# A change to a kernel

A Trainium2 kernel in raw Bass. Each change is traced through the code before it is run; then its result is given, and at the end why.

## The inputs

From the reference program:

~~~python
D_MODEL = 1024
BATCH = 1
SEQ = 512
DEPTH = 2
N_META = 16
GRID_W = 64
Q_BLOCK = 128
HEAD_DIM = 64
A_HEADS = D_MODEL // 256
A_VDIM = 2 * HEAD_DIM
B_HEADS = D_MODEL // 128
B_KV_HEADS = 2
C_HEADS = D_MODEL // 64
C_KV_HEADS = 2
WINDOW = 128
D_FF = 4 * D_MODEL
REL_BUCKETS = 32
REL_MAX_DIST = 128
REL_HEADS = A_HEADS + C_HEADS
ROPE_THETA = 10000.0
ROPE_AXIS_DIM = HEAD_DIM // 2
EPS = 1e-6
NEG_INF = -1e30
N_EVEN = (DEPTH + 1) // 2
N_ODD = DEPTH // 2
A_Q = A_HEADS * 2 * HEAD_DIM
A_K = A_HEADS * 2 * HEAD_DIM
A_V = A_HEADS * A_VDIM
B_Q = B_HEADS * HEAD_DIM
B_K = B_KV_HEADS * HEAD_DIM
B_V = B_KV_HEADS * HEAD_DIM
EVEN_SPLITS = (A_Q, A_Q + A_K, A_Q + A_K + A_V, A_Q + A_K + A_V + B_Q, A_Q + A_K + A_V + B_Q + B_K)
EVEN_IN = A_Q + A_K + A_V + B_Q + B_K + B_V
EVEN_MIX = A_HEADS * A_VDIM + B_HEADS * HEAD_DIM
C_Q = C_HEADS * HEAD_DIM
C_K = C_KV_HEADS * HEAD_DIM
ODD_SPLITS = (C_Q, C_Q + C_K)
ODD_IN = C_Q + 2 * C_K
ODD_MIX = C_HEADS * HEAD_DIM
def setup_inputs(seed=0):
    out = dict(first_inputs(seed))
    for name, value in second_inputs(seed + 1).items():
        if name != "x":
            out[name + "_2"] = value
    return out
def setup_inputs(seed=0):
    import zlib
    import numpy as np
    out = dict(_drawn_inputs(seed))
    spreads = {}
    factors = {'qk_norm': 8.0,
     'sinks': 8.0,
     'g_mix_2': 3.339,
     'a_re_2': 200.0,
     'a_im_2': 77.696,
     'log_dt_2': 95.704,
     'b_re_2': 148.32,
     'b_im_2': 155.528,
     'c_re_2': 154.752,
     'c_im_2': 137.104,
     'g_ffn_2': 3.1}
    for name, (base, spread) in spreads.items():
        noise = np.random.default_rng([zlib.crc32(name.encode()), seed]).standard_normal(out[name].shape)
        drawn = base * np.exp(spread * noise) if base else spread * noise
        out[name] = __import__('jax').numpy.asarray(drawn.astype(out[name].dtype))
    for name, factor in factors.items():
        out[name] = (out[name] * factor).astype(out[name].dtype)
    return out
~~~

## The kernel

This version passes the check below. Parts that the changes do not touch are left out, as marked.

~~~python
from contextlib import ExitStack, contextmanager
import math
import numpy as np
import concourse.bass as bass
from concourse import mybir
F32 = mybir.dt.float32
F32R = mybir.dt.float32r
I32 = mybir.dt.int32
ALU = mybir.AluOpType
ACT = mybir.ActivationFunctionType
AX_X = mybir.AxisListType.X
ds = bass.ds
P = 128
D_MODEL = 1024
SEQ = 512
# ... lines 16 to 19 left out
DT = D_MODEL // P
EPS = 1e-6
NEG = -1e30
MLP_HALF = 16
# ... lines 24 to 30 stand in the diff
ON_POOL = (P3, P4)
# ... lines 32 to 38 stand in the diff
WARM = 8
BIAS_W = 928
# ... lines 41 to 52 left out
SUPER = 8
# ... lines 54 to 92 left out
    def __init__(self, eng, sems, split=False):
        self.split = split
        self.eng, self.sems, self.n, self.i, self.per = eng, sems, {}, None, {}
    def at(self, name, back=0):
        v = self.n.get(name, 0) - back
        assert v > 0, name
        if self.i is None or not self.per.get(name, 0):
            return v
        v = self.i * self.per[name] + v
        if self.split:
            v = self.eng.to_reg(v)
            self.eng.wait_ge(self.sems[name], 1)
        return v
    def due(self, name, back=0):
        return self.n.get(name, 0) > back
    def up(self, name, by=1):
        self.saw(name, by)
        return by
    def saw(self, name, by=1):
        self.n[name] = self.n.get(name, 0) + by
    @contextmanager
    def loop(self, turns, per):
        before = dict(self.n)
# ... lines 116 to 135 left out
    def __init__(self, name, step, steps, body, peel=0, tail=0, order=None, **more):
        self.order = order
        self.name, self.step, self.steps, self.body, self.peel = name, step, steps, body, peel
        units = {len(t) for t in step}
        self.count = steps * sum(len(t) for t in step)
# ... lines 141 to 144 left out
        self.tiles, self.units = len(step) * body, units.pop()
# ... lines 146 to 148 left out
        at = self.peel * self.body
# ... lines 150 to 159 left out
            emit(at + n, 1)
class Quad:
# ... lines 162 to 167 stand in the diff
            self.block = {"B22": old["B11"], "B12": old["T1"], "B11": old["T2"], "B21": old["B22"],
                          "T2": old["T3"], "T3": old["T4"]}
# ... lines 170 to 172 left out
        for role in ("B22", "B12", "B11", "B21"):
            loaded[self.block[role]] += 16
        self.loaded = {role: loaded[self.block[role]] for role in ("B22", "B12", "B11", "B21")}
        self.sum = {role: 4 * g + n for n, role in enumerate(("T3", "T1", "T2", "T4"), 1)}
        own = [i for i in range(7) if i not in ON_POOL]
        self.low = {i: len(x) * g + n for x in (own, ON_POOL) for n, i in enumerate(x, 1)}
    def done(self, i):
        return 7 * self.g + i + 1
# ... lines 181 to 190 left out
        self.done = []
def transposed_blocks_program(nc, a, out):
# ... lines 193 to 197 left out
    w_down = [kview(a["w_down"][i]) for i in range(2)]
    w_in_2, w_attn_proj = kview(a["w_in_2"][0]), kview(a["w_attn_proj_2"][0])
    w_glu_a, w_glu_b, w_out_2 = kview(a["w_glu_a_2"][0]), kview(a["w_glu_b_2"][0]), kview(a["w_out_2"][0])
    w_gate, w_ffn_up, w_ffn_down = (kview(a[n][0]) for n in ("w_ffn_gate_2", "w_ffn_up_2", "w_ffn_down_2"))
    w_ple_gate, w_ple_proj = kview(a["w_ple_gate_2"][0]), kview(a["w_ple_proj_2"][0])
    def part_up(x, tiles):
        return Projection(f"up1{x}", [[(w_up[1], x * PART_TILES * P, 0, 8, "hn2")]], tiles, 4, peel=tiles // 4,
                          hidden_full=1, hidden_hi=1, hidden_lo=1)
    def mlp_up(i, half):
        return Projection(f"up{i}{half}", [[(w_up[i], half * MLP_HALF * P, 0, 8, "hn")]], MLP_HALF, 4, peel=4, hidden_full=1, hidden_hi=1, hidden_lo=1)
    def mlp_down(i, half):
        more = dict(h_hi=1, h_lo=1, square=1, sumsq=1) if half else {}
        k0 = half * MLP_HALF
        return Projection(f"down{i}{half}", [[(w_down[i], 0, k0, 8, "mid"), (w_down[i], 0, k0 + 8, 8, "mid")]], DT, 2,
                          peel=4 if i == half == 0 else 1, **more)
# ... lines 213 to 219 stand in the diff
                         order=[12, 13, 14, 15, 16, 17, 8, 9, 10, 11, 0, 4, 1, 5, 2, 6, 3])
    even_last = Projection("even_last", [[(w_in_even, 0, 0, 8, "hn")]], 1, 1, order=[7])
    even_out = Projection("even_out", [[(w_out_even, 0, 0, 8, "mix")]], DT, 4, peel=1, **prep)
# ... lines 223 to 244 left out
    middle = Projection("middle", mid_step, 1, 1)
    SPREAD_AT, at = {}, 0
    for n in (5, 6, 7):
        for kind, count in (("gate_ssm", 2), ("glu_a", 1), ("glu_b", 1)):
            SPREAD_AT[kind, n] = range(at, at + count)
            at += count
    out_2 = Projection("out_2", [[(w_out_2, 0, 0, 8, "mixed")]], DT, 4, peel=1, **prep)
# ... lines 252 to 260 stand in the diff
                 Projection("ple_gates1", [[(w_ple_gate, 0, 0, 8, "hn2")]], 3, 3, order=[4, 5, 6])]
    ple_last = Projection("ple_last", [[(w_ple_gate, 0, 0, 8, "hn2")]], 1, 1, order=[7])
    order = [even_in, even_last, even_out]
# ... lines 264 to 273 stand in the diff
        def sb(stack, name, shape, dt=F32):
            return stack.enter_context(nc.sbuf_tensor(name, shape, dt))[tuple(slice(None) for _ in shape)]
        h = sb(ctx, "h", [P, DT, LEN])
        raw = sb(ctx, "raw", [P, 4, 8, P])
        w_hi = sb(ctx, "w_hi", [P, 2, 8, P], F32R)
        w_lo = sb(ctx, "w_lo", [P, 2, 8, P], F32R)
        ident = sb(ctx, "ident", [P, P])
# ... lines 281 to 285 left out
        with ExitStack() as s:
            third_hi = sb(s, "third_hi", [P, PART_PAIRS, P], F32R)
            third_lo = sb(s, "third_lo", [P, PART_PAIRS, P], F32R)
# ... lines 289 to 301 left out
            hr_hi = sb(s, "hr_hi", [P, DT, SEQ], F32R)
            hr_lo = sb(s, "hr_lo", [P, DT, SEQ], F32R)
# ... lines 304 to 367 left out
            pair_sums = sb(s, "pair_sums", [P, 4, SEQ // 2])
            blocks = sb(s, "blocks", [P, 6, PART_PAIRS, P])
            hid_2 = sb(s, "hid_2", [P, 2, 2, SEQ])
# ... lines 371 to 424 left out
        sel_r, = over(AT_SCAN + 7 * SEQ, ("sel_r", [P, 4, P], F32R))
        y_in, = over(AT_U + 4 * SEQ, ("y_in", [P, 2, 2 * SEQ]))
# ... lines 427 to 441 stand in the diff
        ops_ = [ctx.enter_context(nc.psum_tensor(f"ops{b}", [P, 512], F32))[:, :] for b in range(2)]
        bias_d = nc.dram_tensor("bias_d", [20, N_REL], F32).ap()
# ... lines 444 to 451 left out
        sems = {n: ctx.enter_context(nc.semaphore(n)) for n in (
            "raw0", "raw1", "raw2", "raw3",
            "hi", "lo",
            "unit_used",
            "full0", "full1",
            "stored0", "stored1",
# ... lines 458 to 475 left out
        block = ctx.enter_context(nc.Block())
        rstd_tok = stat[:, 0, 0:4]
        no_sums = stat[:, 1, 0:2]
        LATE = (DT - 1) * P
        def token_half(n):
            return slice(SEQ // 2 * n, SEQ // 2 * n + SEQ // 2)
        def tile(buf, m):
            return buf[:, m, :] if isinstance(m, int) else buf[:, ds(m, 1), :].rearrange("p a n -> p (a n)")
# ... lines 484 to 487 left out
        acc1 = [t[:, LEAD:LEAD + LEN] for t in flat]
        acc2 = [t[:, 0, :] for t in acc]
        def real(t):
# ... lines 491 to 505 stand in the diff
            r = (1, 4, 16)[g]
            return t if g == 0 else t.rearrange("p (i r) -> p r i", r=r)
# ... lines 508 to 512 left out
        class Pair:
            joint = False
            split = 0
            def turned_metas(self, bank):
                first, n = (1 if self.differ else 0), (1 if self.differ or self.joint else 2)
# ... lines 518 to 576 left out
        A_METAS.tiles = [[N_META + P * k for k in range(4)]] * 2
# ... lines 578 to 582 left out
        A_METAS.blocks = [(slice(32 * hd, 32 * hd + 32), slice(hd % 2 * P, hd % 2 * P + P)) for hd in range(4)]
        A_METAS.mixed = [x[:, 0:4, SEQ:LEN] for x in (mix_e_hi, mix_e_lo)]
        A_METAS.part = lambda x: x.rearrange("p (h m) -> p h m", m=32)[:, :, 0:N_META]
# ... lines 586 to 609 left out
        B_METAS.tiles = [[P * k for k in range(4)]] * 2
# ... lines 611 to 614 left out
        B_METAS.part = lambda x: x.rearrange("p (v c) -> p v c", v=2)[:, :, 0:32].rearrange(
            "p v (j m) -> p v j m", j=2)
# ... lines 617 to 626 left out
        C_PAIRS, WINDOWS, at = [], [], 0
# ... lines 628 to 667 left out
        def result(T, kind=""):
            b = take(T, kind)
            T.saw(f"{kind}full{b}")
            return b
        def others(T, kind=""):
# ... lines 673 to 677 left out
        def _(sp):
            T = start(sp)
            def load(dst, src, name):
                sp.dma_start(dst, src).then_inc(sems[name], T.up(name, 16))
# ... lines 682 to 781 left out
            def load_blocks(q):
                old = q.before
                for role in ("B22", "B12", "B11", "B21"):
                    if old and role == "B22":
                        sp.wait_ge(sems["product_lo"], old.low[P1])
                        sp.wait_ge(sems["weight_sum"], old.sum["T1"])
                    elif old and role == "B12":
                        sp.wait_ge(sems["product_lo"], old.low[P5])
                        sp.wait_ge(sems["weight_sum"], old.sum["T2"])
                    elif old and role == "B11":
                        sp.wait_ge(sems["product_lo"], old.low[P6])
                        sp.wait_ge(sems["weight_sum"], old.sum["T4"])
# ... lines 794 to 800 stand in the diff
                    if q.part == part:
                        load_blocks(q)
            for part, pj in enumerate(up_parts):
# ... lines 804 to 817 left out
            def ends_load(ri):
                for k in (0, 1):
                    if ri == 0:
                        T.saw(f"ends_out{k}", 4 * 16)
                        sp.wait_ge(sems[f"ends_out{k}"], T.at(f"ends_out{k}"))
                load(ends_w[:, ri].rearrange("p a b -> p (a b)"), ends_d[ri], "tab_in")
# ... lines 824 to 835 stand in the diff
            units(ple_last)
# ... lines 837 to 842 left out
        def _(pool):
            T = start(pool)
            def low(slot, part):
                T.saw("hi")
                pool.wait_ge(sems["hi"], T.at("hi"))
                nc.gpsimd.tensor_tensor(w_lo[:, part], raw[:, slot], w_hi[:, part].bitcast(F32),
                                              ALU.subtract).then_inc(sems["lo"], T.up("lo"))
# ... lines 850 to 860 left out
            def normalise(pairs, place):
                for s, p in enumerate(pairs, place):
# ... lines 863 to 865 left out
                    S = probs_1[0:p.nq, (s + LAG) % RING, 0, 0:p.width]
# ... lines 867 to 897 left out
            def product_low(q, i):
                hi, lo = weights_of(q, i)
                pool.wait_ge(sems["product_hi"], q.done(i))
                nc.gpsimd.tensor_tensor(lo, block_of(q, PRODUCTS[i][0]), hi.bitcast(F32), ALU.subtract).then_inc(
                    sems["product_lo_pool"], 1)
# ... lines 903 to 912 left out
        def _(pe):
            T = start(pe)
            mm = nc.tensor.matmul
            def open_(kind=""):
                b = take(T, kind)
                if T.due(f"{kind}stored{b}"):
                    pe.wait_ge(sems[f"{kind}stored{b}"], T.at(f"{kind}stored{b}"))
                return b
            def close(ins, b, kind=""):
                ins.then_inc(sems[f"{kind}full{b}"], T.up(f"{kind}full{b}"))
                T.saw(f"{kind}stored{b}")
# ... lines 924 to 1083 left out
            def transposes(kind, pairs):
                b = open_(kind)
                for out, x, k in pairs:
                    t = (tps if kind == "t_" else ops_)[b]
                    ins = nc.tensor.transpose(out(t), x, ident[k:k + x.shape[0], k:k + x.shape[0]])
                close(ins, b, kind)
# ... lines 1090 to 1206 left out
            first_tiles = [open_("t_") for _ in range(2)]
# ... lines 1208 to 1322 left out
            def mlp():
# ... lines 1324 to 1326 left out
                project(by_name["up00"], None, H_LO, first_stats, turns)
                project(by_name["down00"], None, ("hidden_lo", MLP_HALF), None, tables)
# ... lines 1329 to 1341 stand in the diff
                    return (ops_[0] if i in (P5, P3) else tps[0] if i == P2 else tps[1])[:, 0:SEQ // 2]
                def open_product(q, i):
                    old = q.before
                    pe.wait_ge(sems["product_hi"], q.done(i))
                    if i == P1 and old and old.before:
                        pe.wait_ge(sems["product_kept"], old.before.done(P7))
                    if i == P2 and old:
                        pe.wait_ge(sems["product_kept"], old.done(P2))
                    if i == P5 and old:
                        pe.wait_ge(sems["product_kept"], old.done(P3))
                    if i == P6:
                        pe.wait_ge(sems["product_kept"], q.done(P1))
                    if i == P3:
                        pe.wait_ge(sems["product_kept"], q.done(P5))
                    if i == P4 and old:
                        pe.wait_ge(sems["product_kept"], old.done(P4))
                    if i == P7:
                        pe.wait_ge(sems["product_kept"], q.done(P6))
                def high(q, i, ks):
                    hi, form = weights_of(q, i)[0], PRODUCTS[i][1]
                    opens = i in (P1, P2, P5, P4)
                    for k in ks:
                        if q.first and i in (P1, P2, P5):
                            ready(i, k)
                        mm(region(q, i), hi[:, k, :], form_hi[:, form, k, :], start=opens and k == 0, stop=False,
                           skip_group_check=not opens)
                        mm(region(q, i), hi[:, k, :], form_lo[:, form, k, :], start=False, stop=False,
                           skip_group_check=not opens)
                def low(q, i, ks):
                    lo, form = weights_of(q, i)[1], PRODUCTS[i][1]
                    opens = i in (P1, P2, P5, P4)
# ... lines 1373 to 1389 stand in the diff
                    whole(q, P1)
                    if q.first:
# ... lines 1392 to 1395 left out
                        for i in (P2, P5):
                            high(q, i, rest)
# ... lines 1398 to 1403 stand in the diff
            project(odd_kv, None, H_LO, first_stats)
            project(odd_q, None, after={0: lambda: value_tokens(qkv_o, 9)})
# ... lines 1406 to 1547 left out
            def both_stats():
# ... lines 1549 to 1554 left out
                b = open_("o_")
                close(mm(ops_[b][:], ones[:], real(sumsq), start=True, stop=True), b, "o_")
# ... lines 1557 to 1573 stand in the diff
                for n in range(4):
                    b = open_() if n % 2 == 0 else b
                    for k in range(2):
                        ins = three(acc[b][:, n % 2, :], part, 2 * n + k, p_hi[:, k, :], p_lo[:, k, :], k == 0, k == 1)
                    if n % 2:
                        close(ins, b)
            def turn_result(k):
                T.saw("result")
                pe.wait_ge(sems["result"], T.at("result"))
                transposes("t_", [(lambda t, q=q: t[:, q * P:(q + 1) * P],
                                   out_t[:, k, q * P:(q + 1) * P], 0) for q in range(4)])
            def gate(k):
# ... lines 1586 to 1637 left out
        def _(act):
# ... lines 1639 to 1660 left out
                    act.wait_ge(sems["product"], held[n])
# ... lines 1662 to 1701 left out
            def stored(b):
                act.wait_ge(sems[f"stored{b}"], T.at(f"stored{b}"))
# ... lines 1704 to 1715 left out
                    sems["h_hi"], T.up("h_hi"))
# ... lines 1717 to 1869 left out
                fn(hn_hi[:, k, :], h[:, k, :], ACT.Copy, scale=gains[:, k:k + 1]).then_inc(sems["h_hi"], T.up("h_hi"))
# ... lines 1871 to 1978 left out
                        fn(x, x, ACT.Square).then_inc(sems["hidden_full"], T.up("hidden_full"))
                        act.wait_ge(sems["hidden_full"], T.at("hidden_full"))
                        fn(tile(mid_hi, m), x, ACT.Copy).then_inc(sems["hidden_hi"], T.up("hidden_hi"))
# ... lines 1982 to 1988 left out
            def product_high(q, i):
                role = PRODUCTS[i][0]
                if role in q.loaded:
                    act.wait_ge(sems[f"block{q.block[role]}"], q.loaded[role])
                else:
                    act.wait_ge(sems["weight_sum"], q.sum[role])
                if q.place(i) >= 3:
                    act.wait_ge(sems["product"], q.done(i) - 3)
                elif q.place(i):
                    wait_last()
                elif q.before:
# ... lines 2000 to 2006 stand in the diff
                    fn(form_hi[:, 1:3, m // 2, :], pair[:, 1, :].rearrange("p (h n) -> p h n", h=2), ACT.Copy).then_inc(
                        sems["hidden_hi"], T.up("hidden_hi"))
# ... lines 2009 to 2028 stand in the diff
                        x = pair_mlp[:, m % 2, :]
# ... lines 2030 to 2032 left out
                        fn(x, x, ACT.Square).then_inc(sems["hidden_full"], T.up("hidden_full"))
                        act.wait_ge(sems["hidden_full"], T.at("hidden_full"))
# ... lines 2035 to 2041 left out
                    fn(x, x, ACT.Square).then_inc(sems["hidden_full"], T.up("hidden_full"))
                    act.wait_ge(sems["hidden_full"], T.at("hidden_full"))
                    fn(mr_hi[:, m, :], x, ACT.Copy).then_inc(sems["hidden_hi"], T.up("hidden_hi"))
# ... lines 2045 to 2147 left out
            def group_exponentials(n):
                g, hd = GROUPS_HEADS[n]
                total = lse_at(1, g)
                for b, prev in enumerate(group_keys(n)):
# ... lines 2152 to 2154 left out
                    S = probs_2[:, b, 0:wide(b, prev)]
# ... lines 2156 to 2213 left out
            def middle_tile(m, s, t, b):
# ... lines 2215 to 2257 left out
                    fn(G[:, 0, :], G[:, 0, :], ACT.Sigmoid).then_inc(sems["gate"], T.up("gate"))
# ... lines 2259 to 2287 left out
                if kind == "attn":
                    T.saw("gated")
                    act.wait_ge(sems["gated"], T.at("gated"))
# ... lines 2291 to 2331 stand in the diff
                T.unit += 1
                for n in range(2):
# ... lines 2334 to 2353 left out
                    sems["result"], T.up("result"))
# ... lines 2355 to 2363 left out
                    sems["gate"], T.up("gate"))
# ... lines 2365 to 2378 left out
            act.wait_ge(sems["done"], T.at("done"))
        @block.vector
        def _(dve):
# ... lines 2382 to 2386 left out
            def project(pj, duty=None, own=()):
                def emit(m0, n):
                    for s in range(n):
                        for t, tl in enumerate(pj.step):
                            for u in range(len(tl)):
                                T.saw("hi")
                                T.saw("lo")
                                if u:
                                    T.saw("unit_used")
                            b = take(T, "")
                            T.saw(f"full{b}")
                            if t in own:
                                T.saw(f"stored{b}")
                            duty(m0 + s, s, t, b)
                pj.run(T, emit)
            def store(ins, b):
                ins.then_inc(sems[f"stored{b}"], T.up(f"stored{b}"))
# ... lines 2404 to 2407 left out
                    dve.wait_ge(sems["h_hi"], T.at("h_hi"))
# ... lines 2409 to 2411 left out
                                                     sems["h_lo"], T.up("h_lo"))
# ... lines 2413 to 2467 left out
            def attend(pairs, last_unit):
# ... lines 2469 to 2495 left out
                def shares(s):
                    p = pairs[s]
                    st = stat[0:p.nq, (s + LAG) % RING]
                    if not p.differ:
# ... lines 2500 to 2506 left out
                        S = probs_1[0:p.nq, (s + LAG) % RING, 1, 0:p.width]
# ... lines 2508 to 2582 left out
                dve.wait_ge(sems["h_hi"], T.at("h_hi"))
                v.scalar_tensor_tensor(hn_lo[:, k, :], h[:, k, :], gains[:, k:k + 1], hn_hi[:, k, :].bitcast(F32),
                                       ALU.mult, ALU.subtract).then_inc(sems["h_lo"], T.up("h_lo"))
# ... lines 2586 to 2638 left out
                dve.wait_ge(sems["t_stored0"], T.at("t_stored0"))
                dve.wait_ge(sems["t_stored1"], T.at("t_stored1"))
# ... lines 2641 to 2725 left out
                dve.wait_ge(sems["t_stored0"], T.at("t_stored0"))
                dve.wait_ge(sems["t_stored1"], T.at("t_stored1"))
# ... lines 2728 to 2936 left out
                        dve.wait_ge(sems["hidden_hi"], T.at("hidden_hi"))
                        v.tensor_tensor(tile(mid_lo, m), x, tile(mid_hi, m).bitcast(F32), ALU.subtract).then_inc(
                            sems["hidden_lo"], T.up("hidden_lo"))
# ... lines 2940 to 2961 left out
                    dve.wait_ge(sems["weight_sum"], q.sum["T1"])
                    x, y = "B22", "T1"
                else:
                    dve.wait_ge(sems["weight_sum"], q.sum["T2"])
                    x, y = "B21", "T2"
                v.tensor_tensor(block_of(q, role), block_of(q, x), block_of(q, y), ALU.subtract).then_inc(
                    sems["weight_sum"], 1)
            def product_low(q, i):
                hi, lo = weights_of(q, i)
                dve.wait_ge(sems["product_hi"], q.done(i))
                v.tensor_tensor(lo, block_of(q, PRODUCTS[i][0]), hi.bitcast(F32), ALU.subtract).then_inc(
                    sems["product_lo"], 1)
            def keep(q, i):
# ... lines 2975 to 2980 left out
                dve.wait_ge(sems["product"], q.done(i))
                if i == P2:
                    dve.wait_ge(sems["product_kept"], q.done(P1))
                elif i == P3:
                    dve.wait_ge(sems["product_kept"], q.done(P6))
                elif i == P7:
# ... lines 2987 to 2993 stand in the diff
                a11, a21 = pair[:, 0, token_half(0)], pair[:, 0, token_half(1)]
                a12, a22 = pair[:, 1, token_half(0)], pair[:, 1, token_half(1)]
                s1, s2, s3, s4 = (pair_sums[:, n, :] for n in range(4))
                v.tensor_tensor(s1, a21, a22, ALU.add).then_inc(sems["dve"], T.up("dve"))
                v.tensor_tensor(s3, a11, a21, ALU.subtract).then_inc(sems["dve"], T.up("dve"))
                dve.wait_ge(sems["dve"], T.at("dve", 1))
                step(v.tensor_tensor(s2, s1, a11, ALU.subtract))
                v.tensor_tensor(s4, a12, s2, ALU.subtract).then_inc(sems["pair_sums"], 1)
            def low_inner(pair, m):
                j = m // 2
                dve.wait_ge(sems["hidden_hi"], T.at("hidden_hi"))
                if m % 2:
                    v.tensor_tensor(form_lo[:, 1:3, j, :], pair[:, 1, :].rearrange("p (h n) -> p h n", h=2),
                                    form_hi[:, 1:3, j, :].bitcast(F32), ALU.subtract).then_inc(
                                        sems["hidden_lo"], T.up("hidden_lo"))
# ... lines 3009 to 3026 stand in the diff
                    then = None if q.last else QUADS[q.g + 1]
                    keep(q, P6)
                    if then:
# ... lines 3030 to 3035 stand in the diff
                    keep(q, P4)
# ... lines 3037 to 3042 stand in the diff
                    def hidden(m, s, t, b):
                        x = pair_mlp[:, m % 2, :]
                        dve.wait_ge(sems[f"full{b}"], T.at(f"full{b}"))
# ... lines 3046 to 3051 left out
                            dve.wait_ge(sems["hidden_full"], T.at("hidden_full"))
# ... lines 3053 to 3115 left out
            def scan():
                S = state[:, :, :, 1:].rearrange("p r j (c i) -> p r j c i", i=SUPER)
# ... lines 3118 to 3429 left out
            def gated_inner(G, t, b):
                if t == 0:
                    dve.wait_ge(sems[f"full{b}"], T.at(f"full{b}"))
                    store(v.tensor_tensor(G[:, 0, :], acc2[b], real(rstd), ALU.mult), b)
                    return
                T.saw("gate")
                dve.wait_ge(sems["gate"], T.at("gate"))
                v.tensor_tensor(G[:, 1, :], G[:, 1, :], G[:, 0, :], ALU.mult).then_inc(
                    sems["hidden_full"], T.up("hidden_full"))
                dve.wait_ge(sems[f"full{b}"], T.at(f"full{b}"))
                dve.wait_ge(sems["hidden_full"], T.at("hidden_full"))
                store(v.tensor_tensor(G[:, 0, :], acc2[b], real(rstd), ALU.mult), b)
                dve.wait_ge(sems[f"stored{b}"], T.at(f"stored{b}"))
# ... lines 3443 to 3496 stand in the diff
                dve.wait_ge(sems[f"t_full{b}"], T.at(f"t_full{b}"))
                v.tensor_copy(out_sb[:, :, k * P:(k + 1) * P], tps[b].rearrange("p (q c) -> p q c", q=4)).then_inc(
                    sems[f"t_stored{b}"], T.up(f"t_stored{b}"))
# ... lines 3500 to 3561 left out
~~~

## The check

Each version is built for the chip and then run in the instruction-level simulator with its race detector on. The run must end, and the outputs must be finite and agree with the reference within bounds. A version can fail by a data race, a semaphore race, a deadlock, NaN or inf, wrong values, a read of memory that it has not written, or a refusal by the build. The simulator fills memory that was never written with NaN and refuses most reads of bytes that still belong to an earlier tile.

## Change 1, to the kernel above

~~~diff
--- before.py
+++ after.py
@@ -24,7 +24,9 @@
 PART_TILES = 12
 PART_PAIRS = PART_TILES // 2
 MLP_PARTS = 2
-N_PARTS = MLP_PARTS + 1
+PART_SIZES = (PART_TILES, PART_TILES, 10, PART_TILES)
+N_PARTS = len(PART_SIZES)
+FFN_PART, LAST_PART = MLP_PARTS, MLP_PARTS + 1
 LAST_TILES = 32 - MLP_PARTS * PART_TILES
 PRODUCTS = (("B11", 0), ("B21", 1), ("T1", 3), ("T2", 4), ("B22", 6), ("T4", 2), ("T3", 5))
 P1, P2, P5, P6, P3, P4, P7 = range(7)
@@ -32,7 +34,6 @@
 D_FF = 4096
 FFN = 2816
 FFN_TILES = FFN // P
-FFN_LEFT = FFN_TILES - PART_TILES
 REL = 527
 N_REL = 2 * REL + 1
 REL_PART = -(-N_REL // 4)
@@ -162,6 +163,7 @@
     def __init__(self, g, before, loaded):
         self.g, self.before = g, before
         self.part, self.n = divmod(2 * g, DT)
+        self.pairs = PART_SIZES[self.part] // 2
         self.first, self.last = g % (DT // 2) == 0, g % (DT // 2) == DT // 2 - 1
         if before:
             old = before.block
@@ -213,7 +215,8 @@
     up_parts = [part_up(x, PART_TILES) for x in range(MLP_PARTS)]
     last_up = part_up(MLP_PARTS, LAST_TILES)
     last_down = Projection("last_down", [[(w_down[1], 0, MLP_PARTS * PART_TILES, LAST_TILES, "mr")]], DT, 4, peel=2)
-    ROWS_OF = [(w_down[1], x * PART_TILES) for x in range(MLP_PARTS)] + [(w_ffn_down, 0)]
+    ROWS_OF = [(w_down[1], x * PART_TILES) for x in range(MLP_PARTS)] + [(w_ffn_down, 0), (w_ffn_down, PART_SIZES[FFN_PART])]
+    FIRST_PAIR = [sum(PART_SIZES[:n]) // 2 for n in range(N_PARTS + 1)]
     QUADS = quads()
     prep = dict(h_hi=1, h_lo=1, square=1, sumsq=1)
     even_in = Projection("even_in", [[(w_in_even, 0, 0, 8, "hn")]], 17, 4, peel=4,
@@ -252,9 +255,8 @@
     def part_ffn(name, first, tiles):
         return Projection(name, [[(w_gate, first * P, 0, 8, "hn2")], [(w_ffn_up, first * P, 0, 8, "hn2")]], tiles, 2,
                           peel=tiles // 2)
-    ffn_in, ffn_rest = part_ffn("ffn_in", 0, PART_TILES), part_ffn("ffn_rest", PART_TILES, FFN_LEFT)
-    ffn_down = Projection("ffn_down", [[(w_ffn_down, 0, PART_TILES, FFN_LEFT // 2, "ffn"),
-                                        (w_ffn_down, 0, PART_TILES + FFN_LEFT // 2, FFN_LEFT // 2, "ffn")]], DT, 4, peel=2)
+    ffn_in = part_ffn("ffn_in", 0, PART_SIZES[FFN_PART])
+    ffn_rest = part_ffn("ffn_rest", PART_SIZES[FFN_PART], PART_SIZES[LAST_PART])
     ple_values = [Projection(f"ple_values{x}", [[(w_ple_proj, 0, 0, 2, "p", *(w_ple_proj[:, :, n * P:] for n in (1, 2, 3)))]],
                              1, 1, order=[4 * x]) for x in range(2)]
     ple_gates = [Projection("ple_gates0", [[(w_ple_gate, 0, 0, 8, "hn2")]], 4, 4, order=[0, 1, 2, 3]),
@@ -264,10 +266,10 @@
     for half in range(2):
         order += [mlp_up(0, half), mlp_down(0, half)]
     order += [odd_kv, odd_q, odd_last, odd_out]
-    order += up_parts + [last_up, last_down, middle, out_2, ffn_in, ffn_rest, ffn_down, ple_values[0], ple_gates[0], ple_values[1], ple_gates[1], ple_last]
+    order += up_parts + [last_up, last_down, middle, out_2, ffn_in, ffn_rest, ple_values[0], ple_gates[0], ple_values[1], ple_gates[1], ple_last]
     by_name = {x.name: x for x in order}
     N_UNITS = sum(x.count for x in order)
-    BEHIND = [sum(x.count for x in order[:order.index(pj) + 1]) for pj in up_parts + [ffn_in]]
+    BEHIND = [sum(x.count for x in order[:order.index(pj) + 1]) for pj in up_parts + [ffn_in, ffn_rest]]
     loads = [len(u) - 4 for x in order for _ in range(x.steps) for t in x.step for u in t]
     ctx = ExitStack()
     with ctx:
@@ -427,15 +429,15 @@
         mix_ssm, = over(AT_U, ("mix_ssm", [P, DT, SEQ]))
         lse, = over(AT_U + DT * SEQ, ("lse", [P, 2, 4, 32]))
         with ExitStack() as s:
-            ffn_hi = sb(s, "ffn_hi", [P, FFN_LEFT, SEQ], F32R)
-            ffn_lo = sb(s, "ffn_lo", [P, FFN_LEFT, SEQ], F32R)
+            sb(s, "pad_p", [P, 2 * 7 * PART_PAIRS * SEQ // 2])
             p_in = sb(s, "p_in", [P, 4, 256])
+            sb(s, "pad_b", [P, 6 * PART_PAIRS * P])
             p_hi = sb(s, "p_hi", [P, 2, SEQ], F32R)
             p_lo = sb(s, "p_lo", [P, 2, SEQ], F32R)
-            values_2 = sb(s, "values_2", [P, 6, SEQ])
         with ExitStack() as s:
             out_t = sb(s, "out_t", [P, DT, SEQ])
             out_sb = sb(s, "out_sb", [P, 4, D_MODEL])
+            values_2 = sb(s, "values_2", [P, 6, SEQ])
         acc = [ctx.enter_context(nc.psum_tensor(f"acc{b}", [P, 2, 512], F32))[:, :, :] for b in range(2)]
         both = ctx.enter_context(nc.psum_tensor("tps", [P, 2, 512], F32))[:, :, :]
         tps = [both[:, b, :] for b in range(2)]
@@ -491,15 +493,15 @@
             return t[:, 0:SEQ]
         SRC = {"hn": (hn_hi, hn_lo, LEN), "mix": None, "mid": (mid_hi, mid_lo, LEN), "hn2": (hr_hi, hr_lo, SEQ), "hq": (hn_hi, hn_lo, SEQ), "mr": (mr_hi, mr_lo, SEQ),
                "attn2": (att_hi, att_lo, SEQ), "y2": (y_hi, y_lo, SEQ), "mixed": (mixed_hi, mixed_lo, SEQ),
-               "ffn": (ffn_hi, ffn_lo, SEQ), "p": (p_hi, p_lo, SEQ)}
+               "p": (p_hi, p_lo, SEQ)}
         MIX = {"even_out": (mix_e_hi, mix_e_lo, LEN), "odd_out": (mix_o_hi, mix_o_lo, SEQ)}
         def weights_of(q, i):
             place, slot = q.place(i) % 3, BEHIND[q.part] + q.place(i) % 3 - 1
             if place == 0:
-                return third_hi[:], third_lo[:]
-            return w_hi[:, slot % 2, 0:PART_PAIRS, :], w_lo[:, slot % 2, 0:PART_PAIRS, :]
+                return third_hi[:, 0:q.pairs], third_lo[:, 0:q.pairs]
+            return w_hi[:, slot % 2, 0:q.pairs, :], w_lo[:, slot % 2, 0:q.pairs, :]
         def block_of(q, role):
-            return blocks[:, q.block[role]]
+            return blocks[:, q.block[role], 0:q.pairs]
         def lse_at(kind, g):
             return divmod(3 * kind + g, 4)
         def reorder(t, g):
@@ -794,7 +796,7 @@
                     elif old:
                         sp.wait_ge(sems["product_lo_pool"], old.low[P3])
                     (w, k0), n = ROWS_OF[q.part], q.n + int(role[2]) - 1
-                    load(block_of(q, role), w[:, k0 + int(role[1]) - 1:k0 + PART_TILES:2, n * P:(n + 1) * P],
+                    load(block_of(q, role), w[:, k0 + int(role[1]) - 1:k0 + 2 * q.pairs:2, n * P:(n + 1) * P],
                          f"block{q.block[role]}")
             def part_blocks(part):
                 for q in QUADS:
@@ -824,12 +826,13 @@
             units(middle, between={5: position_load, 6: mask_load, 7: lambda: ends_load(0), 8: lambda: ends_load(1)})
             units(out_2)
             def load_p():
-                sp.wait_ge(sems["product"], QUADS[-1].done(P7))
+                sp.wait_ge(sems["sums_lo"], FIRST_PAIR[N_PARTS])
                 load(p_in[:], a["p_2"][0, 0].rearrange("(t p) c -> p t c", p=P), "p_in")
             units(ffn_in)
-            part_blocks(MLP_PARTS)
-            units(ffn_rest, {3: load_p})
-            units(ffn_down)
+            part_blocks(FFN_PART)
+            units(ffn_rest)
+            part_blocks(LAST_PART)
+            load_p()
             for x in range(2):
                 units(ple_values[x])
                 units(ple_gates[x])
@@ -1329,13 +1332,22 @@
                 project(by_name["up01"], None, None, None, {0: lambda: turn_powers(3)})
                 project(by_name["down01"], None, ("hidden_lo", MLP_HALF))
             mlp()
+            def turn_p():
+                T.saw("p_in", 16)
+                pe.wait_ge(sems["p_in"], T.at("p_in"))
+                for c in range(2):
+                    b = open_()
+                    for q in range(4):
+                        ins = nc.tensor.transpose(acc2[b][:, q * P:(q + 1) * P], p_in[:, q, c * P:(c + 1) * P], ident[:])
+                    close(ins, b)
             def down_by_products(part):
+                pairs = PART_SIZES[part] // 2
                 def ready(i, k):
                     form = PRODUCTS[i][1]
                     if form > 2:
-                        pe.wait_ge(sems["sums_lo"], part * PART_PAIRS + k + 1)
+                        pe.wait_ge(sems["sums_lo"], FIRST_PAIR[part] + k + 1)
                     else:
-                        pe.wait_ge(sems["hidden_lo"], T.at("hidden_lo", PART_TILES - 1 - 2 * k - (form > 0)))
+                        pe.wait_ge(sems["hidden_lo"], T.at("hidden_lo", 2 * pairs - 1 - 2 * k - (form > 0)))
                 def region(q, i):
                     if i in (P1, P6, P7):
                         return acc[q.g % 2][:, 1, 0:SEQ // 2]
@@ -1373,17 +1385,17 @@
                     pe.wait_ge(sems["product_lo_pool" if i in ON_POOL else "product_lo"], q.low[i])
                     for k in ks:
                         ins = mm(region(q, i), lo[:, k, :], form_hi[:, form, k, :], start=False,
-                                 stop=k == PART_PAIRS - 1, skip_group_check=not opens)
-                        if k == PART_PAIRS - 1:
+                                 stop=k == pairs - 1, skip_group_check=not opens)
+                        if k == pairs - 1:
                             ins.then_inc(sems["product"], 1)
                 def whole(q, i):
                     open_product(q, i)
-                    high(q, i, range(PART_PAIRS))
-                    low(q, i, range(PART_PAIRS))
+                    high(q, i, range(pairs))
+                    low(q, i, range(pairs))
                 for kind in ("t_stored0", "t_stored1", "o_stored0"):
                     pe.wait_ge(sems[kind], T.at(kind))
-                T.saw("hidden_lo", PART_TILES)
-                most, rest = range(PART_PAIRS - 1), range(PART_PAIRS - 1, PART_PAIRS)
+                T.saw("hidden_lo", 2 * pairs)
+                most, rest = range(pairs - 1), range(pairs - 1, pairs)
                 for q in QUADS:
                     if q.part != part:
                         continue
@@ -1398,6 +1410,8 @@
                             low(q, i, rest)
                     else:
                         whole(q, P2)
+                        if q is QUADS[-1]:
+                            turn_p()
                         whole(q, P5)
                     for i in (P6, P3, P4, P7):
                         whole(q, i)
@@ -1557,17 +1571,12 @@
             project(middle, None, H_LO, both_stats, after_tile=middle_after)
             project(out_2, None, ("mixed_lo", DT))
             project(ffn_in, None, H_LO, second_stats)
-            down_by_products(MLP_PARTS)
+            down_by_products(FFN_PART)
             project(ffn_rest)
-            T.saw("p_in", 16)
-            pe.wait_ge(sems["p_in"], T.at("p_in"))
-            for c in range(2):
-                transposes("t_", [(lambda t, q=q: t[:, q * P:(q + 1) * P], p_in[:, q, c * P:(c + 1) * P], 0)
-                                  for q in range(4)])
-            project(ffn_down, None, ("hidden_lo", FFN_LEFT))
+            down_by_products(LAST_PART)
             T.saw("p_split", 2)
             pe.wait_ge(sems["p_split"], T.at("p_split"))
-            for kind in ("t_stored0", "t_stored1"):
+            for kind in ("stored0", "stored1"):
                 pe.wait_ge(sems[kind], T.at(kind))
             def values(x):
                 part = next_weights()
@@ -2000,7 +2009,7 @@
                     act.wait_ge(sems["product"], q.before.done(P7))
                 fn(weights_of(q, i)[0], block_of(q, role), ACT.Copy).then_inc(sems["product_hi"], 1)
             def sums_high(part, j):
-                act.wait_ge(sems["pair_sums"], part * PART_PAIRS + j + 1)
+                act.wait_ge(sems["pair_sums"], FIRST_PAIR[part] + j + 1)
                 fn(form_hi[:, 3:7, j, :], pair_sums[:], ACT.Copy).then_inc(sems["sums_hi"], 1)
             def round_inner(pair, m):
                 if m % 2:
@@ -2009,20 +2018,35 @@
                 else:
                     fn(form_hi[:, 0, m // 2, :], pair[:, 0, token_half(0)], ACT.Copy).then_inc(
                         sems["hidden_hi"], T.up("hidden_hi"))
-            def by_products(part, pj, duty, first):
+            def round_residual(q):
+                act.wait_ge(sems["product_kept"], q.done(P7))
+                fn(hr_hi[:, q.n:q.n + 2, :], h[:, q.n:q.n + 2, 0:SEQ], ACT.Copy).then_inc(sems["h_hi"], T.up("h_hi", 2))
+            def round_p():
+                for c in range(2):
+                    b = result(T)
+                    act.wait_ge(sems[f"full{b}"], T.at(f"full{b}"))
+                    fn(p_hi[:, c, :], acc2[b], ACT.Copy).then_inc(sems["p_split"], T.up("p_split"))
+                    T.saw(f"stored{b}")
+            def by_products(part, pj, duty, first=None):
                 own = [q for q in QUADS if q.part == part]
                 instead[BEHIND[part]] = lambda: product_high(own[0], P2)
                 project(pj, duty, first=first, carry=True)
                 product_high(own[0], P5)
                 left_over.pop(0)()
-                sums_high(part, PART_PAIRS - 1)
+                sums_high(part, PART_SIZES[part] // 2 - 1)
                 for q in own:
                     for i in range(7):
                         if not q.first or i > P5:
                             product_high(q, i)
+                        if part == LAST_PART and i == P5 and not q.first:
+                            round_residual(q.before)
+                        if q is QUADS[-1] and i == P4:
+                            round_p()
                 act.wait_ge(sems["product"], own[-1].done(P7) - 2)
                 round_unit(BEHIND[part])
                 held[BEHIND[part] + 1] = own[-1].done(P7) - 1
+                if part == LAST_PART:
+                    round_residual(own[-1])
             def mlp_by_parts():
                 for part, pj in enumerate(up_parts):
                     def hidden(m, s, t, b):
@@ -2291,41 +2315,21 @@
                     fn(mixed_hi[:, n, :], G[:, 0, :], ACT.Copy).then_inc(sems["mixed_hi"], T.up("mixed_hi"))
             project(middle, middle_tile, own=[t for t, x in enumerate(MID) if x[0] == "glu_b"], first=both_stats)
             residual(out_2, 48, True)
-            def ffn(m, s, t, b):
-                G = hid_2[:, m % 2]
-                if t == 0:
-                    if m and m % 2 == 0:
-                        sums_high(MLP_PARTS, m // 2 - 1)
-                    stored(b)
-                    fn(G[:, 1, :], G[:, 0, :], ACT.Sigmoid).then_inc(sems["gate"], T.up("gate"))
-                else:
-                    T.saw("hidden_full", 2)
-                    act.wait_ge(sems["hidden_full"], T.at("hidden_full"))
-                    round_inner(pair_ffn, m)
-                    if m == PART_TILES - 2:
-                        product_high(QUADS[MLP_PARTS * DT // 2], P1)
-            def ffn_left(m, s, t, b):
-                G = hid_2[:, m % 2]
-                if t == 0:
-                    stored(b)
-                    fn(G[:, 1, :], G[:, 0, :], ACT.Sigmoid).then_inc(sems["gate"], T.up("gate"))
-                else:
-                    T.saw("hidden_full", 2)
-                    act.wait_ge(sems["hidden_full"], T.at("hidden_full"))
-                    fn(ffn_hi[:, m, :], G[:, 0, :], ACT.Copy).then_inc(sems["hidden_hi"], T.up("hidden_hi"))
-            def round_p():
-                for c in range(2):
-                    b = result(T, "t_")
-                    act.wait_ge(sems[f"t_full{b}"], T.at(f"t_full{b}"))
-                    fn(p_hi[:, c, :], tps[b][:], ACT.Copy).then_inc(sems["p_split"], T.up("p_split"))
-                    T.saw(f"t_stored{b}")
-            by_products(MLP_PARTS, ffn_in, ffn, second_stats)
-            project(ffn_rest, ffn_left, carry=True)
-            left_over.append(round_p)
-            def down(m, s, t, b):
-                stored(b)
-                fn(tile(hr_hi, m), real(tile(h, m)), ACT.Copy).then_inc(sems["h_hi"], T.up("h_hi"))
-            project(ffn_down, down)
+            for part, pj in ((FFN_PART, ffn_in), (LAST_PART, ffn_rest)):
+                def ffn(m, s, t, b):
+                    G = hid_2[:, m % 2]
+                    if t == 0:
+                        if m and m % 2 == 0:
+                            sums_high(part, m // 2 - 1)
+                        stored(b)
+                        fn(G[:, 1, :], G[:, 0, :], ACT.Sigmoid).then_inc(sems["gate"], T.up("gate"))
+                    else:
+                        T.saw("hidden_full", 2)
+                        act.wait_ge(sems["hidden_full"], T.at("hidden_full"))
+                        round_inner(pair_ffn, m)
+                        if m == PART_SIZES[part] - 2:
+                            product_high(QUADS[part * DT // 2], P1)
+                by_products(part, pj, ffn, second_stats if part == FFN_PART else None)
             T.saw("sumsq")
             def keep_values():
                 next_hi(False)
@@ -2987,7 +2991,7 @@
                     dve.wait_ge(sems["product_kept"], q.done(P4))
                 v.tensor_tensor(to, to, y, ALU.add).then_inc(sems["product_kept"], 1)
             def sums_low(part, j):
-                dve.wait_ge(sems["sums_hi"], part * PART_PAIRS + j + 1)
+                dve.wait_ge(sems["sums_hi"], FIRST_PAIR[part] + j + 1)
                 v.tensor_tensor(form_lo[:, 3:7, j, :], pair_sums[:], form_hi[:, 3:7, j, :].bitcast(F32),
                                 ALU.subtract).then_inc(sems["sums_lo"], 1)
             def sums_of_pair(pair):
@@ -3009,18 +3013,33 @@
                 else:
                     v.tensor_tensor(form_lo[:, 0, j, :], pair[:, 0, token_half(0)], form_hi[:, 0, j, :].bitcast(F32),
                                     ALU.subtract).then_inc(sems["hidden_lo"], T.up("hidden_lo"))
+            def low_residual(q):
+                T.saw("h_hi", 2)
+                dve.wait_ge(sems["h_hi"], T.at("h_hi"))
+                v.tensor_tensor(hr_lo[:, q.n:q.n + 2, :], h[:, q.n:q.n + 2, 0:SEQ],
+                                hr_hi[:, q.n:q.n + 2, :].bitcast(F32), ALU.subtract).then_inc(
+                                    sems["h_lo"], T.up("h_lo", 2))
+            def low_p():
+                for c in range(2):
+                    b = result(T)
+                    dve.wait_ge(sems[f"full{b}"], T.at(f"full{b}"))
+                    T.saw("p_split")
+                    dve.wait_ge(sems["p_split"], T.at("p_split"))
+                    store(v.tensor_tensor(p_lo[:, c, :], acc2[b], p_hi[:, c, :].bitcast(F32), ALU.subtract), b)
             def by_products(part):
                 for q in QUADS:
                     if q.part != part:
                         continue
                     if q.first:
                         keep(q, P1)
-                        sums_low(part, PART_PAIRS - 1)
+                        sums_low(part, PART_SIZES[part] // 2 - 1)
                     else:
                         product_low(q, P2)
                         product_low(q, P5)
                         keep(q, P1)
                         weight_sum(q, "T4")
+                        if part == LAST_PART:
+                            low_residual(q.before)
                     product_low(q, P6)
                     keep(q, P2)
                     keep(q, P5)
@@ -3030,6 +3049,8 @@
                         weight_sum(then, "T3")
                     product_low(q, P7)
                     keep(q, P3)
+                    if q is QUADS[-1]:
+                        low_p()
                     if then:
                         weight_sum(then, "T1")
                         product_low(then, P1)
@@ -3037,6 +3058,8 @@
                     if then:
                         weight_sum(then, "T2")
                     keep(q, P7)
+                    if q is QUADS[-1]:
+                        low_residual(q)
             def mlp_by_parts():
                 for part, pj in enumerate(up_parts):
                     ahead = QUADS[part * DT // 2]
@@ -3443,54 +3466,31 @@
                 v.tensor_tensor(G[:, 0, :], G[:, 0, :], G[:, 1, :], ALU.mult).then_inc(
                     sems["hidden_full"], T.up("hidden_full"))
                 T.saw("hidden_hi")
-            ahead = QUADS[MLP_PARTS * DT // 2]
-            def ffn(m, s, t, b):
-                gated_inner(hid_2[:, m % 2], t, b)
-                if t == 0:
-                    if m == PART_TILES - 2:
-                        weight_sum(ahead, "T3")
-                        weight_sum(ahead, "T1")
-                    if m and m % 2 == 0:
-                        sums_low(MLP_PARTS, m // 2 - 1)
-                    if m == PART_TILES - 1:
-                        product_low(ahead, P2)
-                        weight_sum(ahead, "T4")
-                    return
-                if m % 2:
-                    dve.wait_ge(sems["hidden_full"], T.at("hidden_full"))
-                    sums_of_pair(pair_ffn)
-                if m == PART_TILES - 1:
-                    product_low(ahead, P5)
-                low_inner(pair_ffn, m)
-                if m == PART_TILES - 2:
-                    weight_sum(ahead, "T2")
-                    product_low(ahead, P1)
-            def ffn_left(m, s, t, b):
-                G = hid_2[:, m % 2]
-                gated_inner(G, t, b)
-                if t:
-                    dve.wait_ge(sems["hidden_hi"], T.at("hidden_hi"))
-                    v.tensor_tensor(ffn_lo[:, m, :], G[:, 0, :], ffn_hi[:, m, :].bitcast(F32), ALU.subtract).then_inc(
-                        sems["hidden_lo"], T.up("hidden_lo"))
-            project(ffn_in, ffn)
-            by_products(MLP_PARTS)
-            project(ffn_rest, ffn_left)
-            for c in range(2):
-                b = result(T, "t_")
-                dve.wait_ge(sems[f"t_full{b}"], T.at(f"t_full{b}"))
-                T.saw("p_split")
-                dve.wait_ge(sems["p_split"], T.at("p_split"))
-                v.tensor_tensor(p_lo[:, c, :], tps[b][:], p_hi[:, c, :].bitcast(F32), ALU.subtract).then_inc(
-                    sems[f"t_stored{b}"], T.up(f"t_stored{b}"))
-            def down(m, s, t, b):
-                dve.wait_ge(sems[f"full{b}"], T.at(f"full{b}"))
-                hm = real(tile(h, m))
-                store(v.tensor_tensor(hm, hm, acc2[b], ALU.add), b)
-                T.saw("h_hi")
-                dve.wait_ge(sems["h_hi"], T.at("h_hi"))
-                v.tensor_tensor(tile(hr_lo, m), hm, tile(hr_hi, m).bitcast(F32), ALU.subtract).then_inc(
-                    sems["h_lo"], T.up("h_lo"))
-            project(ffn_down, down)
+            for part, pj in ((FFN_PART, ffn_in), (LAST_PART, ffn_rest)):
+                ahead, tiles = QUADS[part * DT // 2], PART_SIZES[part]
+                def ffn(m, s, t, b):
+                    gated_inner(hid_2[:, m % 2], t, b)
+                    if t == 0:
+                        if m == tiles - 2:
+                            weight_sum(ahead, "T3")
+                            weight_sum(ahead, "T1")
+                        if m and m % 2 == 0:
+                            sums_low(part, m // 2 - 1)
+                        if m == tiles - 1:
+                            product_low(ahead, P2)
+                            weight_sum(ahead, "T4")
+                        return
+                    if m % 2:
+                        dve.wait_ge(sems["hidden_full"], T.at("hidden_full"))
+                        sums_of_pair(pair_ffn)
+                    if m == tiles - 1:
+                        product_low(ahead, P5)
+                    low_inner(pair_ffn, m)
+                    if m == tiles - 2:
+                        weight_sum(ahead, "T2")
+                        product_low(ahead, P1)
+                project(pj, ffn)
+                by_products(part)
             clear_sum()
             def keep_result(k):
                 b = result(T, "t_")
~~~

### Trace

Step 1. Hunks in order.
- Constants: `PART_SIZES = (12, 12, 10, 12)`, `N_PARTS` 4, `FFN_PART` 2, `LAST_PART` 3. `FFN_LEFT` goes.
- `Quad` gains `pairs`.
- `ROWS_OF` gains a fourth entry; `FIRST_PAIR` is new.
- `ffn_in` has 10 tiles and `ffn_rest` 12. `ffn_down` leaves, also from `order`; `BEHIND` gains a fourth value.
- SBUF: `ffn_hi` and `ffn_lo` go, pads come, and `values_2` moves behind `out_sb`.
- `weights_of`, `block_of` and the block loads are cut to `q.pairs`.
- SP: `load_p` waits on `sums_lo`; `part_blocks(LAST_PART)` is new.
- PE: `turn_p` uses `acc2` in the last quad; the `ffn_down` project is replaced by products; the final waits become `stored0`, `stored1`.
- ACT: `round_residual`, and `round_p` on `full{b}`.
- DVE: `low_residual` and `low_p`; `ffn` loops over two parts.

Step 2. Sizes. `FIRST_PAIR` is [0, 6, 12, 17, 23]. For part 2 a block load takes rows `k0+r-1 : k0+10 : 2` with k0 = 0: 0..8 or 1..9, five rows, which matches `0:q.pairs` = 5. For part 3, k0 = 10: 10..20 or 11..21, six rows. Together 22 tiles, which is FFN_TILES. PE's last inner index is `pairs - 1`, so `stop` and the `product` increment fall on k = 4 or 5. The counts agree.

Step 3. Pair counters. In part 2, j runs 0..4 and `sums_high` waits for `pair_sums` 13..17. In part 3 it waits for 18..23. Each odd m makes one `pair_sums` increment, so 5 and then 6 arrive. `ready` on PE asks `sums_lo` for the same values. `hidden_lo` rises once per tile, and `2 * pairs - 1 - 2 * k - (form > 0)` gives, for pairs = 5 and k = 0, form 0, back 9: the first tile. For k = 4, form > 0, it gives back 0. Correct.

Step 4. Are the new SBUF overlays safe? `pad_p` is 2·7·6·256 = 21504 words, the size of two seven-form buffers of 6 pairs. `p_in` is 1024 words, equal to `pair_sums`; `pad_b` is 4608, equal to `blocks`; `p_hi` plus `p_lo` is 2048, equal to `hid_2`. The allocation ahead of `pair_sums` is left out, so the base offset is not provable. By size, `p_in` lies on `pair_sums`, whose last reader is `sums_low`, and `sp.wait_ge(sems["sums_lo"], FIRST_PAIR[N_PARTS])` = 23 covers that. `p_hi` is written only after PE's `turn_p`, which follows its waits on all of `hidden_lo`. `values_2` at words 8192..11264 follows `out_sb`, inside the form area, and is written from results PE produces after the last product.

Step 5. Can `round_p` and `low_p` deadlock? The last quad is g = 15. PE runs P1, P2, `turn_p`, P5, P6, P3, P4, P7. `turn_p` needs `p_in`, which SP issues after the blocks of quad 15; the waits of those blocks concern quad 14. ACT runs `round_p` after `product_high(q, P4)`, needing only the two transposes, then `product_high(P7)`. DVE waits for that P7 high part in `product_low(q, P7)`, before `low_p`. ACT never waits on DVE's `low_p` there. No cycle.

Step 6. Do the residual halves agree? ACT calls `round_residual(q.before)` for quads 13, 14 and 15, and once more for 15 at the end: four times two tiles, eight. DVE calls `low_residual` the same four times, each with `T.saw("h_hi", 2)`. ACT waits for `product_kept` = 7g+7 of the quad, the last update to those rows of `h`. `hr_hi` is no longer read by `ffn_rest`, since those products follow it on PE. The increment is `T.up("h_hi", 2)` on a compute instruction. The Trainium skill's overview gives compute semaphores as incrementing by 1; whether 2 is refused cannot be seen here, so this remains a smaller risk.

Step 7. PSUM during the last quad. `turn_p` writes `acc2[b]`, that is `acc[b][:, 0, :]`. Products P1, P6 and P7 use `acc[q.g % 2][:, 1, 0:SEQ // 2]`; the others use `ops_[0]`, `tps[0]` and `tps[1]`. Those are different banks. `open_` waits for the earlier `stored{b}`. Clean.

Step 8. What follows the last products on PE? After `down_by_products(LAST_PART)` come `pe.wait_ge(sems["p_split"], ...)` and the waits on `stored0` and `stored1`. Then `values(0)` takes `next_weights()` and runs n = 0..3 with `three(acc[b][:, n % 2, :], ...)`, b changing at n = 2. So both `acc[0][:, 1, :]` and `acc[1][:, 1, :]` are written, at n = 1 and n = 3.

Step 9. Who still reads `acc[1][:, 1]`? Quad 15 has g % 2 = 1, so its P7 result stands in `acc[1][:, 1, 0:256]`. DVE reads it in `keep(q, P7)`; the operand line is left out, but `dve.wait_ge(sems["product"], q.done(i))` and the add into `to` consume product 112. DVE's order is `keep(q, P3)`, `low_p()`, `keep(q, P4)`, `keep(q, P7)`. The `stored0` and `stored1` that PE waits for are raised inside `low_p`, before both keeps. `p_split` is raised by ACT even earlier.

Step 10. Does another wait order PE behind that keep? `open_` in `values` asks `stored{b}` for the value `low_p` already gave. `next_weights` concerns the weights of unit `BEHIND[3]`; ACT rounds that unit after `product` reaches done(P7) - 2 = 110, and before `round_residual(own[-1])`, the one ACT wait on `product_kept` 112. Pool's low half hangs on `hi`. On `product_kept`, `open_product` for P7 waits only for `done(P6)`. The body of `down_by_products` ends at `whole(q, i)`. No printed line makes PE wait for `product_kept` = 112 before n = 3, or n = 1 if b starts at 1.

Step 11. Did the removed block supply it? Yes. `project(ffn_rest)` and `project(ffn_down)` followed the keeps in DVE order, and their `stored{b}` increments came after `keep(P7)`. Both wrote only `acc2`, bank 0 of each pair. `values` is the first user of bank 1 after the products. The skill's PSUM page says a TensorE write and a VectorE read of one bank and quadrant must be ordered by a semaphore, else a collision is raised.

Step 12. Weighing. The unordered pair is PE's write of `acc[1][:, 1, :]` in `values(0)` against DVE's read in `keep(QUADS[15], P7)`. It exists on every schedule as a missing order, though several matmuls may separate the two in time. The increment by two is a possible build refusal, less likely. Counts, overlays and deadlock checks closed. The forecast is a data race on PSUM.

Verdict before the run: it fails with a data race (chance of passing: 22 in 100).

### Result

The version failed with a data race.

~~~text
PsumBankConflict: PSUM bank conflict (core 0): DVE READ(acc1) and the earlier PE WRITE(acc1) both use PSUM bank 3, partitions 0-31, and nothing orders them: the earlier instruction is PE instruction #12979 and engine DVE is only synchronized with PE instructions through #12960.
Prior Instruction I-15632 :  PE Matmult out=[dt.float32@acc1_set+512:[[1024, 128], [1, 512]]] in=[dt.float32r@p_hi_set:[[1024, 128], [1, 512]], dt.float32r@w_hi_set+768:[[2048, 128], [1, 128]]] start_tensor_calc=True stop_tensor_calc=False tile_size=(128, 128) tile_position=(0, 0) 
Current Instruction I-22787 : DVE TensorTensor wait:S[product_kept]>=111 out=[dt.float32@h_set+3424:[[4224, 128], [528, 2], [1, 256]]] in=[dt.float32@h_set+3424:[[4224, 128], [528, 2], [1, 256]], dt.float32@acc1_set+512:[[1024, 128], [0, 2], [1, 256]]] op=AluOpType.add  update:S[product_kept]++1
~~~

## Trying a fix

Steps 9 to 11 found this: PE #12979 writes `acc1` at +512 (bank 3, n = 3) while `keep(QUADS[15], P7)`, the add waiting on `product_kept` 111, reads it. PE must wait for `product_kept` 112 before `values`; this also covers the other product banks.

~~~diff
--- before.py
+++ after.py
@@ -1575,4 +1575,5 @@
             project(ffn_rest)
             down_by_products(LAST_PART)
+            pe.wait_ge(sems["product_kept"], QUADS[-1].done(P7))
             T.saw("p_split", 2)
             pe.wait_ge(sems["p_split"], T.at("p_split"))
~~~

The new wait asks for 7 * 15 + 7 = 112, the last of the `product_kept` increments, so every keep ends before `values` writes bank 3. No deadlock follows: DVE needs `product` 112, raised by PE beforehand, and ACT has its P7 high part out. The message shows the run already past the products. The remaining risk is a fault in the left-out code behind `values` or in the increments by two, which weighs less than the closed order. Chance of passing: 77 in 100.

The patched version passed the check.

The run confirms that the added wait for `product_kept` 112 closes the fault and neither deadlocks nor uncovers another; the patched version was not run on a chip. The patch cures the missing order and keeps the whole change. It orders a little more than the fault needs: n = 0 and 1 write `acc[0]`, whose last keep precedes `low_p`, so the wait could stand in `values` before n = 2, where b becomes 1.

## Why change 1 failed

The rule that decides the check is that TensorE writing and VectorE reading one bank and quadrant must be ordered, and nothing orders the two here; the Trainium skill's PSUM page says that the two at once raise `PSUM_COLLISION`. Before the change, the `store` increments of `ffn_rest` and `ffn_down` came behind the keeps on DVE, and PE's waits on them protected the read. A chip lacks the order too; an overwrite before the keep would also spoil `h`. Whether the two accesses meet in time on a chip was not run.

The trace in hindsight. Steps 8 to 11 decided it and hold: the bank, the read after `low_p`, the missing wait, and the projections that had supplied it. Of those two only `ffn_down` is removed; `ffn_rest` stays, but now stands ahead of the last products. The trace left n = 1 or n = 3 open; the message settles it as n = 3.

Step 5 is false in "needing only the two transposes": `turn_p` issues eight, four into each of two banks. Its no-cycle result stands.

The doubt in step 6 about `T.up("h_hi", 2)` is settled for the check: the patched version keeps it and is not refused. On a chip it is not run. Step 4 rested on left-out allocation lines for the base offset, and step 9 on the left-out operand line of `keep`, which the message now shows.

To carry over. When a change removes or moves work that stood between the last read of a PSUM bank and the next writer of that bank on another engine, find which wait now orders that writer behind the read; a semaphore raised earlier on the same DVE queue does not.
